# A change to a kernel

A Trainium2 kernel in raw Bass. Each change is traced through the code before it is run; then its result is given, and at the end why.

## The inputs

From the reference program:

~~~python
D_MODEL = 1024
BATCH = 1
SEQ = 128
DEPTH = 2
DEC_BATCH = 1
DEC_SEQ = 256
PAST_LEN = 128
GRID_W = 64
N_MIXERS = 2
N_HYENA_LAYERS = (DEPTH + 1) // 2
N_ATTN_LAYERS = DEPTH // 2
SHORT_CONV = 3
FILTER_HIDDEN = 64
N_BANDS = 16
POS_EMB_DIM = 1 + 2 * N_BANDS
DECAY_TARGET = 1e-2
FAST_DECAY_PCT = 0.3
SLOW_DECAY_PCT = 1.5
N_HEADS = 16
HEAD_DIM = D_MODEL // N_HEADS
WIN_ROWS = 8
WIN_COLS = 16
Q_BLOCK = 128
N_GROUPS = 4
EXPERTS_PER_GROUP = 4
N_EXPERTS = N_GROUPS * EXPERTS_PER_GROUP
TOP_K = 2
D_EXPERT = 512
DEEPNORM_ALPHA = (2 * DEPTH) ** 0.25
DEEPNORM_BETA = (8 * DEPTH) ** -0.25
LN_EPS = 1e-5
kernel_name = 'hybrid_hyena_natten_hmoe_diffusion_step'
~~~

The reference program's inputs, by name, type and shape:

~~~text
x_prompt: float32 [1, 128, 1024]
x_sample: float32 [1, 256, 1024]
cache_k: float32 [1, 1, 16, 128, 64]
cache_v: float32 [1, 1, 16, 128, 64]
c: float32 [1, 1024]
c_ctx: float32 [1024]
w_ada: float32 [2, 1024, 6144]
b_ada: float32 [2, 6144]
ln_g: float32 [2, 2, 1024]
ln_b: float32 [2, 2, 1024]
hy_w_in: float32 [1, 1024, 3072]
hy_b_in: float32 [1, 3072]
hy_conv_w: float32 [1, 3, 3072]
hy_conv_b: float32 [1, 3072]
hy_f_w1: float32 [1, 33, 64]
hy_f_b1: float32 [1, 64]
hy_f_w2: float32 [1, 64, 64]
hy_f_b2: float32 [1, 64]
hy_f_w3: float32 [1, 64, 2048]
hy_f_freq: float32 [1, 64]
hy_decay: float32 [1, 2048]
hy_d: float32 [1, 1024]
hy_w_out: float32 [1, 1024, 1024]
hy_b_out: float32 [1, 1024]
na_w_qkv: float32 [1, 1024, 3072]
na_b_qkv: float32 [1, 3072]
na_rpb: float32 [1, 16, 15, 31]
na_w_out: float32 [1, 1024, 1024]
na_b_out: float32 [1, 1024]
moe_w_group: float32 [2, 1024, 4]
moe_b_group: float32 [2, 4]
moe_w_expert: float32 [2, 1024, 16]
moe_b_expert: float32 [2, 16]
moe_w_up: float32 [2, 16, 1024, 1024]
moe_w_down: float32 [2, 16, 512, 1024]
~~~

## The kernel

This version passes the check below. Parts that the changes do not touch are left out, as marked.

~~~python
import itertools
import math
from contextlib import ExitStack
import numpy as np
import concourse.bass as bass
from concourse import mybir
D = 1024
KT = D // 128
PROMPT, SAMPLE = 128, 256
TOK = PROMPT + SAMPLE
TT = TOK // 128
COND = [0, 1, 1]
# ... lines 13 to 26 left out
SEQ_AT = [(0, PROMPT, 1), (PROMPT, TOK, PROMPT + 2)]
TOKENS_AT = [slice(1, 1 + PROMPT), *(slice(PROMPT + 2 + k, PROMPT + 2 + k + 255, 2) for k in range(2))]
NEG = -1.0e30
RING = 6
EXTRA = 5
ADA_W, IN_W, OUT_W, QKV_W = 12, 6, 2, 6
MOE_W = 3 * EXPERTS
COND_SEG = [("cond0", 0, 0), ("cond1", 0, 1), ("cond2", 0, 2), ("cond3", 0, 3), ("cond4", 0, 11),
            ("cond5", 1, 0), ("cond6", 1, 1), ("cond7", 1, 2), ("cond8", 1, 3), ("cond9", 0, 9)]
DOTS = [[4, 5, 6, 7, 8, 10], [4, 5, 6, 7, 8, 9, 10, 11]]
# ... lines 37 to 43 stand in the diff
W_AT, W_SLOT, W_COUNT, W_PREV = {}, [], [], []
def place_weights():
    free, held, last, loads = list(range(RING)), [], {}, {}
    for name in LOAD_ORDER:
        n = PIECES.get(name, 1)
        W_AT[name] = len(W_SLOT)
        if name.startswith("moe"):
            early = [RING + 1] if name == "moe0" else []
            turn = free[:-OUT_W] + early + free[-OUT_W:] + [s for s in (RING + 1, RING + 2, RING, RING + 3, RING + 4) if s not in early]
            slots = [turn[s % len(turn)] for s in range(MOE_W)]
# ... lines 54 to 69 left out
    return [(f"out{l}_00", 1), (f"out{l}_01", 1), (f"out{l}_10", 1), (f"xf{l}_0", 2), (f"out{l}_11", 1), (f"logit{l}_0", 1), (f"tok{l}_0", 2),
            (f"out{l}_20", 1), (f"xf{l}_1", 2), (f"out{l}_21", 1), (f"logit{l}_1", 1), (f"tok{l}_1", 2),
            (f"gf{l}", 1), (f"xf{l}_2", 2), (f"logit{l}_2", 1), (f"tok{l}_2", 2), (f"rank{l}", 1)]
G_AT = {}
_at = 0
for _name, _n in [("mlp0", 1), ("decay0", 1), ("decay1", 1), ("mlp1", 1), ("decay2", 1), ("decay3", 1),
                  ("cond0", 1), ("filt0", 4), ("cond0_sum", 1), ("cond1", 1), ("filt1", 4), ("cond1_sum", 1),
                  ("cond2", 1), ("filt2", 4), ("cond2_sum", 1), ("cond3", 1), ("cond3_sum", 1), ("xm0", 8),
                  *[p for s in range(IN_W) for p in ((f"in_{s}", 4), *([(f"filtK{q}", 4) for q in range(3)] if s == 0 else []))
                    if s < 5],
# ... lines 80 to 92 stand in the diff
    shift = 0
    for first, fixed, bank in (("out0_00", "xf0_2", 4), ("qk", "qk", 6), ("out1_00", "xf1_2", 4)):
        if g >= G_AT[first]:
            shift = bank - G_AT[fixed] % 8
    return (g + shift) % 8
V_ADA, V_CC, V_CS, V_BQK = 0, 96, 104, 112
V_BIN, V_CW, V_CB = 128, 152, 224
V_LNG, V_LNB = 248, 280
V_COLS = 312
MLP_W1, MLP_W2, MLP_COL = TOK, TOK + FH, TOK + 3 * FH
# ... lines 103 to 115 left out
def shape_constants():
# ... lines 117 to 125 left out
    cp, sp = tables(PROMPT)
# ... lines 127 to 129 left out
    for L in (PROMPT, SAMPLE):
        pos = np.arange(L, dtype=np.float32)[by_parity if L == SAMPLE else slice(None), None]
# ... lines 132 to 151 left out
def side_by_side(A, feat, cols):
# ... lines 153 to 161 left out
    for i, n in enumerate(("hy_f_b1", "hy_f_b2", "hy_f_freq")):
# ... lines 163 to 178 left out
def build(nc, A, y_prompt, y_sample, new_k, new_v):
# ... lines 180 to 184 left out
    with ctx:
# ... lines 186 to 191 left out
        RK = RTOK + 12288
# ... lines 193 to 237 left out
        rows_moe = at("rows_moe", [128, 3, D], RK + 8192)
# ... lines 239 to 264 left out
        order_key, order_rank, order_at, base_new = (at(n, [128, EXPERTS], RM + 3520 + 64 * i)
                                                     for i, n in enumerate(("order_key", "order_rank", "order_at", "base_new")))
# ... lines 267 to 308 left out
        mv = at("mv", [128, TT, 2], o); o += 32
        sd = at("sd", [128, 3, TT], o); o += 64
# ... lines 311 to 315 left out
        def sem(name):
            return ctx.enter_context(nc.semaphore(name))
        w_loaded = [sem(f"w_loaded{r}") for r in range(RING + EXTRA)]
        expert_done = [sem(f"expert_done{l}") for l in range(DEPTH)]
        group_ready = sem("group_ready")
        evacuated = [sem(f"evacuated{b}") for b in range(8)]
        first_in, x_in, filt_in, rows_in, rows_moe_in, moe_in, att_in, dft_in, skip_in, skip_ready = (
            sem(n) for n in ("first_in", "x_in", "filt_in", "rows_in", "rows_moe_in", "moe_in", "att_in", "dft_in", "skip_in", "skip_ready"))
        scond_ready, mod_ready, scond_zero = sem("scond_ready"), sem("mod_ready"), sem("scond_zero")
        cond_sum_ready = sem("cond_sum_ready")
        sb_ready, dot_done = sem("sb_ready"), sem("dot_done")
        ones_ready, in0_half, row_ready = sem("ones_ready"), sem("in0_half"), sem("row_ready")
        rows_landed = sem("rows_landed")
        marg_ready, mh_ready, decay_ready, taps_ready = (
            sem(n) for n in ("marg_ready", "mh_ready", "decay_ready", "taps_ready"))
        tap_ready = sem("tap_ready")
        mlp_in, dabs_in, hdif_ready = sem("mlp_in"), sem("dabs_in"), sem("hdif_ready")
        tmp_ready, Y_moved = sem("tmp_ready"), sem("Y_moved")
        mirror_ready = [sem(f"mirror_ready{h}") for h in range(2)]
        ftmp_ready, hsum_ready = sem("ftmp_ready"), sem("hsum_ready")
        guards_ready, z_ready, z_used, u_ready = (
            sem(n) for n in ("guards_ready", "z_ready", "z_used", "u_ready"))
        var_ready, sd_ready, mean_ready, norm_done, ln_done, dve_step = (
            sem(n) for n in ("var_ready", "sd_ready", "mean_ready", "norm_done", "ln_done", "dve_step"))
        ex_ready, ex_done, M_ready, nb_ready, idx_ready = (
            sem(n) for n in ("ex_ready", "ex_done", "M_ready", "nb_ready", "idx_ready"))
        s_ready, max_ready, p_ready, rden_ready, t_ready, pv_done, o_evac, bias_in, pad_ready = (
            sem(n) for n in ("s_ready", "max_ready", "p_ready", "rden_ready", "t_ready", "pv_done", "o_evac",
                             "bias_in", "pad_ready"))
        pt_ready = [sem(f"pt_ready{i}") for i in range(2)]
        scaled = [sem(f"scaled{i}") for i in range(2)]
        bias_in = [sem(f"bias_in{i}") for i in range(3)]
        kv_out, bv_in = sem("kv_out"), sem("bv_in")
# ... lines 349 to 355 stand in the diff
            moe_sems.append({n: sem(f"{n}{l}") for n in (
                "oh_pair", "oh_ready", "gathered", "picks_ready", "list_summed", "list_ready", "hot_ready", "picks_step", "rows_named", "rows_stored", "x_added", "rows0_in", "rows1_in", "xgT_ready", "up_ready", "sa_ready",
                "he_ready", "heT_ready", "y_ready", "y_step", "y3_ready", "oh_first_ready", "ohT_ready", "srow_ready", "combined")})
        block = ctx.enter_context(nc.Block())
        def whole_pairs(total):
            return (total >> 1) * 2 + 1
        def bank_at(t, o):
            return ps[2 + o][:, 256 * t:256 * t + 256] if t < 2 else ps[6 + o // 2][:, 256 * (o % 2):256 * (o % 2) + 256]
        def bank_spans(t):
# ... lines 365 to 370 stand in the diff
            return ring[W_SLOT[W_AT[f"sb{l}"]]]
        def rows_by_dve(l, p):
            return (len(DOTS[0]) if l == 1 else 0) + p + 1
        def wait_weights(eng, i):
            eng.wait_ge(w_loaded[W_SLOT[i]], 16 * W_COUNT[i])
        def wait_group(eng, g):
            eng.wait_ge(group_ready, g + 1)
        def wait_evacuated(eng, g):
            eng.wait_ge(evacuated[g % 8], g // 8 + 1)
        def wait_all_evacuated(eng, end):
# ... lines 381 to 383 left out
        def _(sp):
            def last_group(j):
                for seg, _, _ in COND_SEG:
                    if j == W_AT[seg]:
                        return G_AT[seg]
                for l in range(DEPTH):
                    if 0 <= j - W_AT[f"out{l}"] < OUT_W:
                        return G_AT[f"out{l}_2{j - W_AT[f'out{l}']}"]
                for s in range(IN_W):
                    if j == W_AT[f"in_{s}"]:
                        return G_AT[f"in_{s}"] + 3
                for s in range(QKV_W):
                    if j == W_AT[f"qkv_{s}"]:
                        return G_AT["qk"] + 4 * s + 3 if s < 4 else G_AT[f"v_{s - 4}2"]
            def wait_slot_free(i):
                j = W_PREV[i]
                if j is None:
                    return
                for l in range(DEPTH):
                    m = W_AT[f"moe{l}"]
                    if m <= j < m + MOE_W:
                        sp.wait_ge(expert_done[l], (j - m) // 3 + 1)
                        return
                    if j == W_AT[f"sb{l}"]:
                        sp.wait_ge(dot_done, rows_by_dve(l, len(DOTS[l]) - 1))
                        return
                    for r, n in enumerate(DOTS[l]):
# ... lines 411 to 414 left out
            def load(i, src, k):
                wait_slot_free(i)
                sp.dma_start(w_view(i, k, 4096 // k), src.rearrange("(k p) n -> p k n", p=128)
                             ).then_inc(w_loaded[W_SLOT[i]], 16)
            def load_biases():
                sp.wait_ge(ln_done, TT * 2)
# ... lines 421 to 425 left out
            def experts(l):
                up, down = A["moe_w_up"][l], A["moe_w_down"][l]
                first = W_AT[f"moe{l}"]
                def piece(i, src):
                    sp.dma_start(w_view(i, 4, 1024), src.rearrange("o (k p) n -> p (o k) n", p=128)
# ... lines 431 to 439 left out
                for i in range(MOE_W):
# ... lines 441 to 445 left out
                    if e < FIRST:
                        who = slice(e, e + 1)
# ... lines 448 to 462 left out
                    elif slot == RING:
                        sp.wait_ge(group_ready, G_AT[f"tok{l}_2"] + 2)
                        sp.wait_ge(ln_done, TT * (2 * l + 1))
# ... lines 466 to 471 left out
            def rows_after_experts(l):
                sp.wait_ge(expert_done[l], EXPERTS - 1)
                for src, r in ((A["ln_g"][l, 1], 1), (A["ln_b"][l, 1], 2)):
                    sp.dma_start(rows_moe[:, r, :], bass.AP(src.tensor, src.offset, [[0, 128], [1, D]])).then_inc(rows_moe_in, 16)
# ... lines 476 to 478 left out
            def load_named(name):
# ... lines 480 to 482 left out
                elif name == "in_0":
                    i = W_AT[name]
                    wait_slot_free(i)
                    for b, landed in enumerate((in0_half, w_loaded[W_SLOT[i]])):
# ... lines 487 to 512 left out
            for name in LOAD_ORDER[LOAD_ORDER.index("in_0"):LOAD_ORDER.index("out0")]:
# ... lines 514 to 517 left out
                    sp.dma_start(skip[0:1, :], bass.AP(A["hy_d"].tensor, A["hy_d"].offset, [[D, 1], [1, D]])).then_inc(skip_in, 16)
            for s in range(OUT_W):
                load(W_AT["out0"] + s, A["hy_w_out"][0][:, s * 512:(s + 1) * 512], 8)
            experts(0)
            for name in LOAD_ORDER[LOAD_ORDER.index("cond7"):LOAD_ORDER.index("out1")]:
                if name == "qkv_0":
                    rows_after_experts(0)
                load_named(name)
            for s in range(OUT_W):
                load(W_AT["out1"] + s, A["na_w_out"][0][:, s * 512:(s + 1) * 512], 8)
            experts(1)
# ... lines 529 to 539 stand in the diff
                sp.wait_ge(ln_done, 3 * TT + 3 + h)
                sp.dma_start(y_sample[0, 0:128, hs], x[:, 1, hs]).then_inc(y_out, 16)
            sp.wait_ge(y_out, 96)
        @block.gpsimd
        def _(pool):
            def row_to_all(dst, src, n):
                return pool.dma_start(dst, bass.AP(src.tensor, src.offset, [[0, 128], [1, n]]))
            for n in range(6):
                t, h = divmod(n, 2)
                pool.wait_ge(ftmp_ready, 2 * n + 2)
                nc.gpsimd.tensor_tensor(hdif[:, t, h * 512:(h + 1) * 512], ftmp[n % 2][:, 0, :], ftmp[n % 2][:, 1, :], ALU.subtract
# ... lines 551 to 558 left out
            def mirrored(r):
                hs = slice(0, 512)
                both = ((K[:, 0, r, hs], ALU.add), (Y[:, 2, r, hs], ALU.subtract))
                if r == 1:
                    both = ((K[:, 0, r, hs], ALU.subtract), (Y[:, 2, r, hs], ALU.add))
                for dst, op in both:
                    nc.gpsimd.tensor_tensor(dst, Y[:, 1, r, hs], Y[:, 2, r, hs], op).then_inc(mirror_ready[0], 1)
            for n in range(5):
                h, q = divmod(n, 3)
                hs = slice(h * 512, (h + 1) * 512)
                for r in range(2):
                    pool.wait_ge(tmp_ready, 2 * n + r + 1)
                    nc.gpsimd.tensor_tensor(Y[:, q, r, hs], Y[:, q, r, hs], ytmp[n % 2][:, r, :], (ALU.subtract, ALU.add)[r]
# ... lines 572 to 580 left out
            def moe_side(l):
# ... lines 582 to 587 left out
                pool.wait_ge(var_ready, TT * (2 * l + 1))
# ... lines 589 to 591 left out
                nc.gpsimd.tensor_tensor(x[:, 2, :], x[:, 2, :], row_beta[:], ALU.add).then_inc(ln_done, 1)
# ... lines 593 to 624 left out
                load_group(1, slice(1, 2), 1)
                load_group(2, slice(2, 3), 0)
# ... lines 627 to 639 left out
            pool.wait_ge(ln_done, TT * 2)
# ... lines 641 to 646 left out
                n = 128 if u < PAIRS else 384
                pool.wait_ge(rden_ready, u + 1)
                p = P[:, u % 3, 0, 0:n]
                nc.gpsimd.tensor_scalar_mul(p, p, den[:, 2 * u:2 * u + 1]).then_inc(scaled[0], 1)
            pool.wait_ge(o_evac, 6)
            pool.wait_ge(kv_out, 32)
            load_rows(1, A["na_b_out"])
            load_beta(1)
            moe_side(1)
            pool.wait_ge(rows_moe_in, 64)
# ... lines 657 to 665 stand in the diff
                if g >= 8:
                    wait_evacuated(pe, g - 8)
                return ps[bank_of(g)]
            def mm(out, lhsT, rhs, first=True, last=True):
                return nc.tensor.matmul(out, lhsT, rhs, start=first, stop=last)
            def cond_rows_of(k):
                name, l, n0 = COND_SEG[k]
                i = W_AT[name]
                out = bank(G_AT[name])
                wait_weights(pe, i)
                w = w_view(i, 8, 512)
                for j in range(KT):
                    q = slice(32 * (j % 4), 32 * (j % 4) + 32)
# ... lines 679 to 696 left out
            def transpose_tiles(name, src, count):
                for j in range(count):
                    out = bank(G_AT[name] + j)
                    for t in range(TT):
                        last = nc.tensor.transpose(out[:, t * 128:(t + 1) * 128], src[:, t, j * 128:(j + 1) * 128], ident[:])
                    last.then_inc(group_ready, 1)
            def turn_tile(name, src, t):
                for h in range(2):
                    out = bank(G_AT[name] + h)
                    for j in range(4):
                        last = nc.tensor.transpose(out[:, j * 128:(j + 1) * 128], src(4 * h + j, t), ident[:])
                    last.then_inc(group_ready, 1)
            def x_block(j, t):
                return x[:, t, j * 128:(j + 1) * 128]
            def to_tokens(name, src):
                for t in range(TT):
                    for h in range(2):
                        out = bank(G_AT[name] + 2 * t + h)
                        for j in range(4):
                            last = nc.tensor.transpose(out[:, j * 128:(j + 1) * 128], src(4 * h + j, t), ident[:])
# ... lines 717 to 723 left out
            def filter_taps(t):
                for h in range(2):
                    for d in range(2):
                        f = slice(d * FH, (d + 1) * FH)
# ... lines 728 to 750 left out
            def spectrum_into(out, q, h, cos_src, sin_src):
                cs = slice(h * 512, (h + 1) * 512)
                for r, src in enumerate((cos_src, sin_src)):
                    if q == 0:
                        last = mm(out[r][:, :], (Cp, Sp)[r], src[:, 0, cs])
                    else:
                        for k in range(2):
                            last = mm(out[r][:, :], (Cs, Ss)[r][:, k, (q - 1) * 128:q * 128], src[:, 1 + k, cs],
# ... lines 759 to 762 left out
            for s in range(IN_W):
# ... lines 764 to 782 left out
                if s == 0:
# ... lines 784 to 788 left out
                    for h in range(2):
                        cs = slice(h * 512, (h + 1) * 512)
                        for r, src in enumerate((hsum, hdif)):
                            for k in range(2):
                                mm(bank(G_AT[f"filtK{1 + h}"] + 2 * r + k)[:, :], (Cs, Ss)[r][:, k, 0:128], src[:, 1 + k, cs]
# ... lines 794 to 812 left out
            def prompt_back(j):
                out = bank(G_AT["inv"] + j)
                js = slice(j * 128, (j + 1) * 128)
                mm(out[:, 0:128], Y[:, 0, 0, js], Cpi, True, False)
                mm(out[:, 0:128], Y[:, 0, 1, js], Spi, False, True)
            def sample_back(j):
                out = ps[bank_of(G_AT["inv"] + j)]
                js = slice(j * 128, (j + 1) * 128)
                for part, src in enumerate((K[:, 0, :, js], Y[:, 2, :, js])):
                    cols_of = slice(128 * part, 128 * part + 128)
                    for r in range(2):
                        last = mm(out[:, 128 + 128 * part:256 + 128 * part], src[:, r, :], (Ci, Si)[r][:, cols_of], r == 0, r == 1)
# ... lines 825 to 837 left out
            def project_out(l, src):
                def half(t, h):
# ... lines 840 to 843 left out
                    for k in range(KT):
                        last = mm(out[:, :], src[:, k, t * 128:(t + 1) * 128], w[:, k, :], k == 0, k == KT - 1)
                    last.then_inc(group_ready, 1)
                def turn(t):
                    for h in range(2):
                        out = bank(G_AT[f"xf{l}_{t}"] + h)
                        pe.wait_ge(norm_done, 2 * TT * 2 * l + 2 * t + h + 1)
                        for j in range(4):
                            last = nc.tensor.transpose(out[:, j * 128:(j + 1) * 128], x_block(4 * h + j, t), ident[:])
# ... lines 853 to 860 left out
                def rows_of(t):
                    turn_tile(f"tok{l}_{t}", lambda j, t: hT[:, j, t * 128:(t + 1) * 128], t)
# ... lines 863 to 887 left out
            def moe(l):
# ... lines 889 to 897 left out
                pe.wait_ge(ln_done, TT * 2 * l + 2)
# ... lines 899 to 1000 left out
                pe.wait_ge(ln_done, TT * 2 * l + 3)
# ... lines 1002 to 1010 left out
                    nb, total = nb_next, nb + total
                total = whole_pairs(total)
                pe.wait_ge(S["ohT_ready"], total + 1)
                combine_last(total)
            project_out(0, yT)
            moe(0)
            cond_rows_of(7)
            cond_rows_of(8)
            cond_sum_of(7)
            cond_sum_of(8)
# ... lines 1021 to 1029 stand in the diff
                for k in ks:
                    last = mm(out[:, :], hT[:, k, t * 128:(t + 1) * 128], w[:, k, :], k == 0, k == KT - 1)
# ... lines 1032 to 1049 stand in the diff
                w = w_view(i, 8, 512)
# ... lines 1051 to 1059 stand in the diff
            wait_weights(pe, W_AT["qkv_5"])
            for t in range(TT):
                bank(G_AT[f"v_1{t}"])
                value_steps(1, t, range(KT))
            wait_all_evacuated(pe, G_AT["v_10"])
            for h in range(2):
                out = bank(G_AT["kctx"] + h)
                for j in range(4):
                    last = nc.tensor.transpose(out[:, j * 128:(j + 1) * 128], kT[:, 4 * h + j, 0:128], ident[:])
                last.then_inc(group_ready, 1)
# ... lines 1070 to 1075 left out
            def scores(u):
# ... lines 1077 to 1080 left out
                d = [slice(DH * i, DH * i + DH) for i in range(2)]
# ... lines 1082 to 1091 left out
            def flip(u):
# ... lines 1093 to 1097 left out
                for i in range(2):
                    for c in range(1 if u < PAIRS else 3):
                        cs = slice(c * 128, (c + 1) * 128)
                        last = nc.tensor.transpose(ps[4 + i][:, cs], P[:, u % 3, i, cs], ident[:])
                last.then_inc(t_ready, 1)
            def weigh(u):
# ... lines 1104 to 1110 left out
                for c, val in enumerate(values):
                    for i in range(2):
                        hs = slice((2 * j + i) * DH, (2 * j + i + 1) * DH)
# ... lines 1114 to 1127 left out
        def _(act):
# ... lines 1129 to 1132 left out
            def cond_rows_copied(k):
                name, l, n0 = COND_SEG[k]
                g = G_AT[name]
                wait_group(act, g)
                nc.scalar.activation(arow_at[l][:, n0 % 2, :], ps[bank_of(g)][:, :], ACT.Copy).then_inc(evacuated[g % 8], 1)
            def cond_sum_copied(k):
                name, l, n0 = COND_SEG[k]
                g = G_AT[f"{name}_sum"]
                wait_group(act, g)
                nc.scalar.activation(mod[l][:, 4 * n0:4 * n0 + 4, :].rearrange("p f c -> p (f c)"), ps[bank_of(g)][:, 0:8],
                                     ACT.Copy).then_inc(evacuated[g % 8], 1)
# ... lines 1144 to 1152 left out
            cond_rows_copied(0)
            decays(1)
            cond_sum_copied(0)
            decays(2)
            cond_rows_copied(1)
            cond_sum_copied(1)
            cond_rows_copied(2)
            cond_sum_copied(2)
            cond_rows_copied(3)
            cond_sum_copied(3)
# ... lines 1163 to 1169 left out
            def modulate_odd(name, l, shift, scale, dst=hT):
                for j in range(1, KT, 2):
                    g = G_AT[name] + j
                    wait_group(act, g)
                    for c, (a, b) in enumerate(((0, PROMPT), (PROMPT, TOK))):
# ... lines 1175 to 1192 left out
            for n in range(24):
# ... lines 1194 to 1209 left out
                if n == 19:
                    cond_rows_copied(9)
            cond_sum_copied(9)
            cond_rows_copied(4)
# ... lines 1214 to 1220 left out
            cond_sum_copied(4)
            cond_rows_copied(5)
            cond_sum_copied(5)
            cond_rows_copied(6)
            cond_sum_copied(6)
            for n in range(4):
                g = G_AT["gm0"] + n
                wait_group(act, g)
                if n == 2:
                    act.wait_ge(mirror_ready[1], 1)
                nc.scalar.activation(gate[:, n // 2, (n % 2) * 512:(n % 2 + 1) * 512], ps[bank_of(g)][:, :], ACT.Copy
                                     ).then_inc(evacuated[g % 8], 1)
            def normalize(n, t):
# ... lines 1234 to 1243 stand in the diff
                    if len(spans) == 2 or i % 2 == 1:
                        ins.then_inc(norm_done, 1)
            def modulate_upper(name, l, shift, scale, t):
                g = G_AT[name] + 1
                wait_group(act, g)
                c = COND[t]
                for j in range(4):
                    last = nc.scalar.activation(hT[:, 4 + j, t * 128:(t + 1) * 128], ps[bank_of(g)][:, j * 128:(j + 1) * 128], ACT.Identity,
                                                bias=mod[l][:, shift + 4 + j, c:c + 1], scale=mod[l][:, scale + 4 + j, c:c + 1])
                last.then_inc(evacuated[g % 8], 1)
# ... lines 1254 to 1260 left out
            def moe(l):
                S = moe_sems[l]
                normalize(2 * l, 0)
                modulate_upper(f"xf{l}_0", l, 24, 32, 0)
                rows_of(l, 0)
                normalize(2 * l, 1)
                modulate_upper(f"xf{l}_1", l, 24, 32, 1)
                normalize(2 * l, 2)
                modulate_upper(f"xf{l}_2", l, 24, 32, 2)
# ... lines 1270 to 1279 left out
                    nc.scalar.activation(sa[:], ps[0][:, 0:128], ACT.Silu).then_inc(S["sa_ready"], 1)
                act.wait_ge(spread_ready, l + 1)
                for k in range(2):
                    nc.scalar.activation(pos_all[:, k, :], ps[6 + k][:, 0:TOK], ACT.Copy).then_inc(spread_evac, 1)
                act.wait_ge(nb_ready, l + 1)
                total = act.value_load(NBi[0:1, NB_ALL:NB_ALL + 1], min_val=EXPERTS, max_val=MAX_BLOCKS)
                gated(0)
                with act.Fori(1, whole_pairs(total)) as g:
                    gated(g)
                nc.scalar.activation(sd[:, 1, 0:1], credit[:, 7:8], ACT.Sqrt)
# ... lines 1290 to 1314 stand in the diff
            act.wait_ge(eps_ready, 1)
            act.wait_ge(mod_ready, 3)
            moe(0)
            condition_rows(1)
            for j in range(KT):
                g = G_AT["qk"] + KT + j
                wait_group(act, g)
                nc.scalar.activation(kT[:, j, :], ps[bank_of(g)][:, 0:TOK], ACT.Identity,
                                     bias=VT[:, V_BQK + KT + j:V_BQK + KT + j + 1]).then_inc(evacuated[g % 8], 1)
            for h in range(2):
                wait_evacuated(act, G_AT[f"v_{h}0"])
# ... lines 1326 to 1336 left out
            def exponentials(u):
                for i in range(2):
                    m = slice(2 * u + i, 2 * u + i + 1)
# ... lines 1340 to 1364 left out
        def _(dve):
            v = nc.vector
            steps = [0]
            def link(ins):
                steps[0] += 1
                ins.then_inc(dve_step, 1)
                dve.wait_ge(dve_step, steps[0])
# ... lines 1372 to 1418 left out
            for n in range(2):
                g = G_AT[f"mlp{n}"]
                wait_group(dve, g)
                p = slice(0, FH * (n + 1))
# ... lines 1423 to 1435 left out
            for t in range(TT):
                dve.wait_ge(decay_ready, t + 1)
                for h in range(2):
                    n = 2 * t + h
                    hs = slice(h * 512, (h + 1) * 512)
# ... lines 1441 to 1455 left out
            def sample_spectrum(h):
                hs = slice(h * 512, (h + 1) * 512)
                for r in range(2):
# ... lines 1459 to 1463 left out
                    v.tensor_tensor(odd, a, b, ALU.subtract).then_inc(evacuated[g % 8], 1)
            cond_done(0, 0, 16, G_AT["cond3_sum"] + 1)
            v.memset(credit[:, 3:4], 0.0).then_inc(mod_ready, 1)
            def modulate_even(name, l, shift, scale, dst=hT):
                for j in range(0, KT, 2):
                    g = G_AT[name] + j
                    wait_group(dve, g)
                    for c, (a, b) in enumerate(((0, PROMPT), (PROMPT, TOK))):
# ... lines 1472 to 1503 left out
            for n in range(6):
                h, q = divmod(n, 3)
                hs = slice(h * 512, (h + 1) * 512)
# ... lines 1507 to 1519 left out
                if n == 5:
                    dve.wait_ge(tmp_ready, 2 * n + 2)
                    for r in range(2):
                        link(v.tensor_tensor(Y[:, q, r, hs], Y[:, q, r, hs], ytmp[n % 2][:, r, :], (ALU.subtract, ALU.add)[r]))
            dve.wait_ge(Y_moved, 10)
            for r in range(2):
                hs = slice(512, 1024)
                ops = ((ALU.add, ALU.subtract), (ALU.subtract, ALU.add))[r]
# ... lines 1528 to 1535 left out
            v.memset(credit[:, 4:5], 0.0).then_inc(mod_ready, 1)
            for j in range(KT):
                g = G_AT["inv"] + j
                wait_group(dve, g)
                v.tensor_tensor(yT[:, j, 0:PROMPT], ps[bank_of(g)][:, 0:PROMPT], x0T[:, j, 1:1 + PROMPT], ALU.mult)
                v.tensor_tensor(yT[:, j, PROMPT:].rearrange("p (m s) -> p s m", s=2),
                                ps[bank_of(g)][:, PROMPT:TOK].rearrange("p (s m) -> p s m", s=2),
                                x0T[:, j, PROMPT + 2:PROMPT + 2 + SAMPLE].rearrange("p (m s) -> p s m", s=2), ALU.mult
                                ).then_inc(evacuated[g % 8], 1)
            def spread_of(n, t, spans):
# ... lines 1546 to 1552 stand in the diff
            def affine_g(t, r):
                link(v.tensor_tensor(x[:, t, :], x[:, t, :], r[:, 1, :], ALU.mult))
            def affine_b(t, beta):
                v.tensor_tensor(x[:, t, :], x[:, t, :], beta, ALU.add).then_inc(ln_done, 1)
            def modulate_lower(name, l, shift, scale, t, half=0):
                g = G_AT[name] + half
                wait_group(dve, g)
                c = COND[t]
                for j in range(4):
                    f = 4 * half + j
                    last = v.tensor_scalar(hT[:, f, t * 128:(t + 1) * 128], ps[bank_of(g)][:, j * 128:(j + 1) * 128],
                                           mod[l][:, scale + f, c:c + 1], mod[l][:, shift + f, c:c + 1], ALU.mult, ALU.add)
                last.then_inc(evacuated[g % 8], 1)
# ... lines 1566 to 1572 left out
            def residual(l):
# ... lines 1574 to 1584 left out
                def add_projection(t):
                    for h in range(OUT_W):
                        g = G_AT[f"out{l}_{t}{h}"]
                        hs = slice(h * 512, (h + 1) * 512)
# ... lines 1589 to 1594 left out
                    center(2 * l, t)
                for t in range(TT):
# ... lines 1597 to 1599 left out
                    modulate_lower(f"xf{l}_{t}", l, 24, 32, t)
# ... lines 1601 to 1608 left out
            def first_of(dst, src, top):
                link(v.tensor_tensor(sc4[:], src, top.unsqueeze(2).to_broadcast([128, TT, 4]), ALU.is_equal))
# ... lines 1611 to 1613 left out
            def moe(l):
# ... lines 1615 to 1629 left out
                for k, oh in enumerate((o1, o2)):
# ... lines 1631 to 1635 left out
                link(v.tensor_tensor(ex[:, 0:12].rearrange("p (t g) -> p t g", t=TT), gl,
                                     mx[:, 0, :].unsqueeze(2).to_broadcast([128, TT, 4]), ALU.subtract))
                v.tensor_tensor(ex[:, 12:15], mx[:, 2, :], mx[:, 1, :], ALU.subtract).then_inc(ex_ready, 1)
# ... lines 1639 to 1642 left out
                link(v.reciprocal(wk[:, 0, :], mx[:, 3, :]))
# ... lines 1644 to 1652 left out
                link(v.tensor_tensor(nbase[:, 16:32], t96[:, 0, :], nbase[:, 0:16], ALU.subtract))
# ... lines 1654 to 1665 left out
                def turned(src):
                    v.transpose(xgT[:].rearrange("p m s -> p (m s)"), src).then_inc(S["xgT_ready"], 1)
# ... lines 1668 to 1674 left out
                link(v.scalar_tensor_tensor(out=order_key[:], in0=blocks, scalar=float(EXPERTS), in1=iota, op0=ALU.mult, op1=ALU.subtract))
# ... lines 1676 to 1689 left out
                link(v.tensor_tensor(base_new[:], base_new[:], nbase[:, 16:32], ALU.subtract))
# ... lines 1691 to 1713 left out
                link(v.tensor_tensor(nbs[:, NB_CUM:NB_CUM + EXPERTS], t96[:, 0, :], nbs[:, 0:16], ALU.subtract))
# ... lines 1715 to 1723 left out
                def group(g, b, count):
# ... lines 1725 to 1748 left out
                    v.tensor_tensor(yv[:], yv[:], y3[:, 0, :], ALU.subtract).then_inc(S["y_step"], 1)
                    dve.wait_ge(S["y_step"], g * 6 + 5)
                    v.tensor_copy(y3[:, 1, :], yv[:]).then_inc(S["y_step"], 1)
                    dve.wait_ge(S["y_step"], g * 6 + 6)
                    v.tensor_tensor(y3[:, 2, :], yv[:], y3[:, 1, :], ALU.subtract).then_inc(S["y3_ready"], 1)
                group(0, 1, 1)
                group(1, 0, 1)
                with dve.Fori(1, total >> 1) as i:
                    group(i * 2, 1, i + 1)
                    group(i * 2 + 1, 0, i + 1)
# ... lines 1759 to 1794 stand in the diff
                wait_group(dve, g)
                v.tensor_scalar(qT[:, j, :], ps[bank_of(g)][:, 0:TOK], VT[:, V_BQK + j:V_BQK + j + 1], DH ** -0.5,
                                ALU.add, ALU.mult).then_inc(evacuated[g % 8], 1)
                for r in (2 * j, 2 * j + 1):
                    dot_row(1, r)
            for r in range(2 * KT, DOT_ROWS[1]):
                dot_row(1, r)
            cond_done(1, 16, 48, None)
            v.memset(credit[:, 4:5], 0.0).then_inc(mod_ready, 1)
            for t in range(TT):
                values(1, t)
            for c, name in enumerate(("gm1a", "gm1b")):
# ... lines 1807 to 1825 left out
            def reciprocals(u):
                dve.wait_ge(p_ready, 2 * u + 2)
                v.reciprocal(den[:, 2 * u:2 * u + 2], den[:, 2 * u:2 * u + 2]).then_inc(rden_ready, 1)
# ... lines 1829 to 1842 left out
            for n in range(units + 4):
                if n < units:
                    maximum(n)
                if 0 <= n - 1 < units:
                    reciprocals(n - 1)
                if 0 <= n - 2 < units:
                    turned(n - 2)
                if n >= 4 and n % 4 == 3:
                    heads_out(n // 4 - 1)
            dve.wait_ge(o_evac, 6)
# ... lines 1853 to 1872 stand in the diff
        "na_w_qkv", "na_b_qkv", "na_rpb", "na_w_out", "na_b_out",
        "moe_w_group", "moe_b_group", "moe_w_expert", "moe_b_expert", "moe_w_up", "moe_w_down"]
_OUTS = [("y_prompt", (1, PROMPT, D)), ("y_sample", (1, SAMPLE, D)),
         ("new_k", (1, 1, HEADS, PROMPT, DH)), ("new_v", (1, 1, HEADS, PROMPT, DH))]
def kernel(**inputs):
    import concourse.bacc as _bacc
    from concourse.bass_utils import run_bass_kernel_spmd as _run
    nc = _bacc.Bacc("TRN2", target_bir_lowering=False, num_devices=1)
    arrays = {n: np.ascontiguousarray(inputs[n]) for n in _INS}
    arrays["na_bias"] = neighbour_bias(arrays.pop("na_rpb")[0])
    arrays["cache_kT"] = np.ascontiguousarray(arrays.pop("cache_k")[0, 0].transpose(0, 2, 1).reshape(D, PAST))
    tables, feat, cols = shape_constants()
    arrays.update(tables)
    arrays.update(side_by_side(arrays, feat, cols))
# ... lines 1887 to 1894 left out
~~~

## The check

Each version is built for the chip and then run in the instruction-level simulator with its race detector on. The run must end, and the outputs must be finite and agree with the reference within bounds. A version can fail by a data race, a semaphore race, a deadlock, NaN or inf, wrong values, a read of memory that it has not written, or a refusal by the build. The simulator fills memory that was never written with NaN and refuses most reads of bytes that still belong to an earlier tile.

## Change 1, to the kernel above

~~~diff
--- before.py
+++ after.py
@@ -37,7 +37,7 @@
 DOT_ROWS = [4 * len(pieces) for pieces in DOTS]
 LOAD_ORDER = ["cond0", "cond1", "cond2", "cond3", "in_0", "sb0", "dot0_4", "in_1", "dot0_5", "dot0_6", "in_2", "dot0_7", "in_3", "dot0_8",
               "in_4", "cond9", "cond4", "in_5", "dot0_10", "cond5", "cond6", "out0", "moe0", "cond7", "cond8",
-              "sb1", "qkv_4", "dot1_4", "qkv_0", "dot1_5", "qkv_1", "dot1_6", "dot1_7", "qkv_2", "dot1_8", "dot1_9", "qkv_3", "dot1_10", "dot1_11",
+              "qkv_4", "sb1", "dot1_4", "qkv_0", "dot1_5", "qkv_1", "dot1_6", "dot1_7", "qkv_2", "dot1_8", "dot1_9", "qkv_3", "dot1_10", "dot1_11",
               "qkv_5", "out1", "moe1"]
 LAST_DOTS = [f"dot{l}_{DOTS[l][-1]}" for l in range(DEPTH)]
 PIECES = {"out0": OUT_W, "out1": OUT_W, "moe0": MOE_W, "moe1": MOE_W}
@@ -80,13 +80,14 @@
                   ("cond9", 1), ("in_5", 4), ("cond9_sum", 1), ("cond4", 1),
                   ("ut", 6), ("cond4_sum", 1), ("cond5", 1), *[(f"dft{n}", 2) for n in range(6)], ("cond5_sum", 1),
                   ("cond6", 1), ("gm0", 4), ("cond6_sum", 1), ("inv", 8), *ending(0),
-                  ("cond7", 1), ("cond8", 1), ("cond7_sum", 1), ("cond8_sum", 1), ("xm1_0", 2), ("xm1_1", 2), ("v_00", 1), ("xm1_2", 2), ("v_01", 1), ("v_02", 1),
+                  ("cond7", 1), ("cond8", 1), ("cond7_sum", 1), ("cond8_sum", 1), ("xm1_2", 2), ("xm1_0", 2), ("v_02", 1), ("xm1_1", 2), ("v_00", 1), ("v_01", 1),
                   ("qk", 16), ("v_10", 1), ("v_11", 1), ("v_12", 1), ("kctx", 2), ("gm1a", 2), ("gm1b", 2), *ending(1)]:
     G_AT[_name] = _at
     _at += _n
+LAST_ORDER = (2, 0, 1)
 APART = {G_AT[f"cond{k}{part}"]: k - 7 for k in (7, 8) for part in ("", "_sum")}
-APART.update({G_AT[name] + h: 2 * t + h for t, name in enumerate(("xm1_0", "xm1_1", "xm1_2")) for h in range(2)})
-APART.update({G_AT[f"v_0{t}"]: t for t in range(3)})
+APART.update({G_AT[f"xm1_{t}"] + h: 2 * n + h for n, t in enumerate(LAST_ORDER) for h in range(2)})
+APART.update({G_AT[f"v_0{t}"]: n for n, t in enumerate(LAST_ORDER)})
 def bank_of(g):
     if g in APART:
         return APART[g]
@@ -349,7 +350,7 @@
         spread_ready, spread_evac, wk_ready, acc_ready, eye_ready, eps_ready = (
             sem(n) for n in ("spread_ready", "spread_evac", "wk_ready", "acc_ready", "eye_ready", "eps_ready"))
         row_scaled = sem("row_scaled")
-        y_out, prompt_scaled, prompt_done = sem("y_out"), sem("prompt_scaled"), sem("prompt_done")
+        y_out, tile2_scaled, tile2_done = sem("y_out"), sem("tile2_scaled"), sem("tile2_done")
         token_rows = [nc.dram_tensor(f"token_rows{l}", [4 * TOK, D // 4], f32).ap() for l in range(DEPTH)]
         moe_sems = []
         for l in range(DEPTH):
@@ -365,6 +366,8 @@
             if t < 2:
                 return [(bank_at(t, o), slice(256 * o, 256 * o + 256)) for o in range(4)]
             return [(ps[6 + h][:, :], slice(512 * h, 512 * h + 512)) for h in range(2)]
+        def norm_place(n, t):
+            return TT * n + (t if n % 2 == 0 else LAST_ORDER.index(t)) + 1
         def w_view(i, k, n):
             return ring[W_SLOT[i]][:, :].rearrange("p (k n) -> p k n", k=k)
         def cond_rows(l):
@@ -529,11 +532,11 @@
             rows_after_experts(1)
             for h in range(2):
                 hs = slice(h * 512, (h + 1) * 512)
-                sp.wait_ge(ln_done, 3 * TT + 1 + h)
+                sp.wait_ge(tile2_done, h + 1)
                 sp.dma_start(y_sample[0, 128:256, hs], x[:, 2, hs]).then_inc(y_out, 16)
             for h in range(2):
                 hs = slice(h * 512, (h + 1) * 512)
-                sp.wait_ge(prompt_done, h + 1)
+                sp.wait_ge(ln_done, 3 * TT + 1 + h)
                 sp.dma_start(y_prompt[0, :, hs], x[:, 0, hs]).then_inc(y_out, 16)
             for h in range(2):
                 hs = slice(h * 512, (h + 1) * 512)
@@ -657,9 +660,9 @@
             for h in range(2):
                 hs = slice(h * 512, (h + 1) * 512)
                 pool.wait_ge(norm_done, 2 * TT * 3 + h + 1)
-                nc.gpsimd.tensor_tensor(x[:, 0, hs], x[:, 0, hs], rows_moe[:, 1, hs], ALU.mult).then_inc(prompt_scaled, 1)
-                pool.wait_ge(prompt_scaled, h + 1)
-                nc.gpsimd.tensor_tensor(x[:, 0, hs], x[:, 0, hs], rows_moe[:, 2, hs], ALU.add).then_inc(prompt_done, 1)
+                nc.gpsimd.tensor_tensor(x[:, 2, hs], x[:, 2, hs], rows_moe[:, 1, hs], ALU.mult).then_inc(tile2_scaled, 1)
+                pool.wait_ge(tile2_scaled, h + 1)
+                nc.gpsimd.tensor_tensor(x[:, 2, hs], x[:, 2, hs], rows_moe[:, 2, hs], ALU.add).then_inc(tile2_done, 1)
         @block.tensor
         def _(pe):
             def bank(g):
@@ -1021,9 +1024,9 @@
             for k in (7, 8):
                 wait_evacuated(pe, G_AT[f"cond{k}_sum"])
             pe.wait_ge(norm_done, 2 * TT + 2)
+            turn_tile("xm1_2", x_block, 2)
+            pe.wait_ge(norm_done, 2 * TT + 4)
             turn_tile("xm1_0", x_block, 0)
-            pe.wait_ge(norm_done, 2 * TT + 4)
-            turn_tile("xm1_1", x_block, 1)
             def value_steps(h, t, ks):
                 w = w_view(W_AT[f"qkv_{4 + h}"], 8, 512)
                 out = ps[bank_of(G_AT[f"v_{h}{t}"])]
@@ -1032,18 +1035,18 @@
                 if k == KT - 1:
                     last.then_inc(group_ready, 1)
             wait_weights(pe, W_AT["qkv_4"])
-            wait_evacuated(pe, G_AT["xm1_0"])
-            value_steps(0, 0, range(4))
+            wait_evacuated(pe, G_AT["xm1_2"])
+            value_steps(0, 2, range(4))
             pe.wait_ge(norm_done, 2 * TT + 6)
-            wait_evacuated(pe, G_AT["xm1_0"] + 1)
-            turn_tile("xm1_2", x_block, 2)
-            value_steps(0, 0, range(4, KT))
+            wait_evacuated(pe, G_AT["xm1_2"] + 1)
+            turn_tile("xm1_1", x_block, 1)
+            value_steps(0, 2, range(4, KT))
+            for h in range(2):
+                wait_evacuated(pe, G_AT["xm1_0"] + h)
+            value_steps(0, 0, range(KT))
             for h in range(2):
                 wait_evacuated(pe, G_AT["xm1_1"] + h)
             value_steps(0, 1, range(KT))
-            for h in range(2):
-                wait_evacuated(pe, G_AT["xm1_2"] + h)
-            value_steps(0, 2, range(KT))
             for s in range(4):
                 i = W_AT[f"qkv_{s}"]
                 wait_weights(pe, i)
@@ -1051,9 +1054,9 @@
                 for f in range(4):
                     out = bank(G_AT["qk"] + 4 * s + f)
                     if s == 0 and f >= 2:
-                        wait_evacuated(pe, G_AT[f"v_0{f - 2}"])
+                        wait_evacuated(pe, G_AT[f"v_0{LAST_ORDER[f - 2]}"])
                     elif s == 1 and f == 0:
-                        wait_evacuated(pe, G_AT["v_02"])
+                        wait_evacuated(pe, G_AT[f"v_0{LAST_ORDER[2]}"])
                     for k in range(KT):
                         last = mm(out[:, 0:TOK], w[:, k, f * 128:(f + 1) * 128], hT[:, k, :], k == 0, k == KT - 1)
                     last.then_inc(group_ready, 1)
@@ -1234,10 +1237,10 @@
                 deviation(n, t)
                 center_tile(n, t)
             def deviation(n, t):
-                act.wait_ge(var_ready, TT * n + t + 1)
+                act.wait_ge(var_ready, norm_place(n, t))
                 nc.scalar.activation(sd[:, 0, t:t + 1], mv[:, t, 1:2], ACT.Sqrt, bias=credit[:, 7:8]).then_inc(sd_ready, 1)
             def center_tile(n, t):
-                act.wait_ge(mean_ready, TT * n + t + 1)
+                act.wait_ge(mean_ready, norm_place(n, t))
                 spans = [(x[:, t, hs], hs) for hs in (slice(0, 512), slice(512, 1024))] if n % 2 == 0 else bank_spans(t)
                 for i, (src, cs) in enumerate(spans):
                     ins = nc.scalar.activation(x[:, t, cs], src, ACT.Identity, bias=sd[:, 2, t:t + 1], scale=sd[:, 0, t:t + 1])
@@ -1290,25 +1293,21 @@
                 act.wait_ge(acc_ready, l + 1)
                 if l == 0:
                     cond_rows_copied(7)
+                deviation(2 * l + 1, 2)
+                center_tile(2 * l + 1, 2)
+                if l == 0:
+                    cond_rows_copied(8)
                 deviation(2 * l + 1, 0)
                 if l == 0:
-                    cond_rows_copied(8)
+                    cond_sum_copied(7)
+                    cond_sum_copied(8)
                 deviation(2 * l + 1, 1)
-                if l == 0:
-                    cond_sum_copied(7)
                 center_tile(2 * l + 1, 0)
-                if l == 0:
-                    cond_sum_copied(8)
-                    center_tile(2 * l + 1, 1)
-                    deviation(2 * l + 1, 2)
-                    center_tile(2 * l + 1, 2)
-                else:
-                    deviation(2 * l + 1, 2)
-                    center_tile(2 * l + 1, 1)
+                center_tile(2 * l + 1, 1)
                 if l == 0:
                     act.wait_ge(mod_ready, 5)
+                    modulate_upper("xm1_0", 1, 0, 8, 0)
                     modulate_upper("xm1_1", 1, 0, 8, 1)
-                    modulate_upper("xm1_2", 1, 0, 8, 2)
                 for b in range(2):
                     act.wait_ge(S[f"rows{b}_in"], ((total >> 1) + 1) * 16)
                 nc.scalar.activation(sd[:, 1, 0:1], credit[:, 7:8], ACT.Copy).then_inc(rows_landed, 1)
@@ -1546,7 +1545,7 @@
                 link(v.bn_aggr(mv[:, t, :], st[:, t, 0:spans, :].rearrange("p a b -> p (a b)")))
                 v.memset(credit[:, 6:7], 0.0).then_inc(var_ready, 1)
             def center(n, t):
-                dve.wait_ge(sd_ready, TT * n + t + 1)
+                dve.wait_ge(sd_ready, norm_place(n, t))
                 link(v.reciprocal(sd[:, 0, t:t + 1], sd[:, 0, t:t + 1]))
                 v.tensor_scalar(sd[:, 2, t:t + 1], mv[:, t, 0:1], sd[:, 0, t:t + 1], -1.0, ALU.mult, ALU.mult
                                 ).then_inc(mean_ready, 1)
@@ -1759,36 +1758,36 @@
                 with dve.Fori(total >> 1, (total + 1) >> 1) as i:
                     group(i * 2, 1, i + 1)
                 dve.wait_ge(acc_ready, l + 1)
-                for t in range(TT):
+                for t in LAST_ORDER:
                     spans = bank_spans(t)
                     for i, (src, _) in enumerate(spans):
                         link(v.bn_stats(st[:, t, i, :], src))
+                        if t == 0 and i == 1:
+                            center(2 * l + 1, 2)
                     spread_of(2 * l + 1, t, len(spans))
-                    if t == 1:
-                        center(2 * l + 1, 0)
-                        center(2 * l + 1, 1)
+                center(2 * l + 1, 0)
+                center(2 * l + 1, 1)
                 if l == 0:
                     cond_done(1, 0, 16, G_AT["cond8_sum"] + 1)
                     v.memset(credit[:, 4:5], 0.0).then_inc(mod_ready, 1)
-                    center(2 * l + 1, 2)
             residual(0)
             moe(0)
+            modulate_lower("xm1_2", 1, 0, 8, 2)
+            modulate_lower("xm1_2", 1, 0, 8, 2, 1)
             modulate_lower("xm1_0", 1, 0, 8, 0)
-            modulate_lower("xm1_0", 1, 0, 8, 0, 1)
             modulate_lower("xm1_1", 1, 0, 8, 1)
-            modulate_lower("xm1_2", 1, 0, 8, 2)
             def values(h, t):
                 g = G_AT[f"v_{h}{t}"]
                 hs = slice(h * 512, (h + 1) * 512)
                 wait_group(dve, g)
                 v.tensor_tensor(tok[:, t, hs], ps[bank_of(g)][:, :], bv[:, hs], ALU.add).then_inc(evacuated[g % 8], 1)
             dve.wait_ge(rows_moe_in, 32)
-            for t in range(TT):
+            for t in LAST_ORDER:
                 wait_group(dve, G_AT[f"xm1_{t}"] + 1)
                 affine_g(t, rows_moe)
                 affine_b(t, rows_moe[:, 2, :])
             dve.wait_ge(bv_in, 16)
-            for t in range(TT):
+            for t in LAST_ORDER:
                 values(0, t)
             for j in range(KT):
                 g = G_AT["qk"] + j
@@ -1853,20 +1852,12 @@
             residual(1)
             moe(1)
             dve.wait_ge(rows_moe_in, 64)
-            for src, hs in bank_spans(2):
-                link(v.scalar_tensor_tensor(out=x[:, 2, hs], in0=src, scalar=mv[:, 2, 0:1], in1=rows_moe[:, 1, hs],
-                                            op0=ALU.subtract, op1=ALU.mult))
-            dve.wait_ge(sd_ready, TT * 3 + 3)
-            link(v.reciprocal(sd[:, 0, 2:3], sd[:, 0, 2:3]))
-            for h in range(2):
-                hs = slice(h * 512, (h + 1) * 512)
-                v.scalar_tensor_tensor(out=x[:, 2, hs], in0=x[:, 2, hs], scalar=sd[:, 0, 2:3], in1=rows_moe[:, 2, hs],
-                                       op0=ALU.mult, op1=ALU.add).then_inc(ln_done, 1)
-            for h in range(2):
-                hs = slice(h * 512, (h + 1) * 512)
-                dve.wait_ge(norm_done, 2 * TT * 3 + 2 + h + 1)
-                link(v.tensor_tensor(x[:, 1, hs], x[:, 1, hs], rows_moe[:, 1, hs], ALU.mult))
-                v.tensor_tensor(x[:, 1, hs], x[:, 1, hs], rows_moe[:, 2, hs], ALU.add).then_inc(ln_done, 1)
+            for t in range(2):
+                for h in range(2):
+                    hs = slice(h * 512, (h + 1) * 512)
+                    dve.wait_ge(norm_done, 2 * TT * 3 + 2 * t + 2 + h + 1)
+                    link(v.tensor_tensor(x[:, t, hs], x[:, t, hs], rows_moe[:, 1, hs], ALU.mult))
+                    v.tensor_tensor(x[:, t, hs], x[:, t, hs], rows_moe[:, 2, hs], ALU.add).then_inc(ln_done, 1)
 _INS = ["x_prompt", "x_sample", "cache_k", "cache_v", "c", "c_ctx", "w_ada", "b_ada", "ln_g", "ln_b",
         "hy_w_in", "hy_b_in", "hy_conv_w", "hy_conv_b", "hy_f_w1", "hy_f_b1", "hy_f_w2", "hy_f_b2", "hy_f_w3",
         "hy_f_freq", "hy_decay", "hy_d", "hy_w_out", "hy_b_out",
~~~

### Trace

1. Hunks in diff order.
 - `LOAD_ORDER`: `qkv_4` now precedes `sb1`; ring slots and `w_loaded` counts may move.
 - `G_AT`/`APART`: groups become xm1_2, xm1_0, v_02, xm1_1, v_00, v_01; banks 0 to 5 are reassigned through `LAST_ORDER = (2, 0, 1)`.
 - Semaphores: `prompt_scaled`/`prompt_done` become `tile2_scaled`/`tile2_done`.
 - `norm_place(n, t)`: count index for `var_ready`, `sd_ready` and `mean_ready`.
 - SP stores: tile 2 waits on `tile2_done`, tile 0 on `ln_done`.
 - Pool tail: final affine on `x[:, 2]` instead of `x[:, 0]`.
 - PE: turns and value steps run 2, 0, 1; the qk waits follow `LAST_ORDER`.
 - ACT: deviations and centers are reordered; modulate_upper now handles xm1_0 and xm1_1.
 - DVE: statistics run in order 2, 0, 1, centers are moved, the modulates, affines and values are reordered, and the final affine covers tiles 0 and 1.

2. Load order. The slot choice for `qkv_4` and `sb1` is in left-out lines of `place_weights`. `load` calls `wait_slot_free(i)`, which uses `W_PREV`, so printed waits follow the computed slots. The residue cannot be settled from the print, and no verdict is drawn from it.

3. Can `norm_place` misnumber a count? For n = 1, tile 2 gives 3+0+1 = 4, tile 0 gives 5, tile 1 gives 6. DVE calls `spread_of` in order 2, 0, 1, so `var_ready` reaches 4, 5, 6 in that order. ACT calls deviation 2, 0, 1, giving `sd_ready` 4, 5, 6. DVE centers 2, 0, 1, giving `mean_ready` 4, 5, 6. For n = 0 the old t+1 remains. For n = 2 the values are 7 to 9, for n = 3 they are 10 to 12; tile 2's center now also runs at l = 1, so all twelve increments exist. The counts agree.

4. Can ACT and DVE block each other? DVE does stats of tile 2 (`var_ready` 4), two spans of tile 0, then `center(1, 2)`, waiting for `sd_ready` 4. ACT supplies that after `var_ready` 4 and `cond_rows_copied(7)`. ACT's `center_tile(1, 2)` needs `mean_ready` 4, which DVE then gives. DVE goes on to `var_ready` 5 and 6, ACT to `sd_ready` 5 and 6, and the centers of tiles 0 and 1 follow. The cond sums wait only for PE, which needs the copied rows of 7 and 8, already issued by ACT ahead of them. No cycle appears.

5. `norm_done` counts. `center_tile` increments twice per tile: two spans with one increment each for t = 2, and spans i = 1 and 3 for t < 2. At n = 1 tile 2 gives 7, 8; tile 0 gives 9, 10; tile 1 gives 11, 12. PE waits for 8, then turns xm1_2; for 10, then xm1_0; for 12, then xm1_1. The SBUF source `x` is complete for every turn.

6. Banks of those turns. Let a = `G_AT["xm1_2"]`. `APART` gives xm1_2 banks 0 and 1, xm1_0 banks 2 and 3, xm1_1 banks 4 and 5. Banks 0 and 1 last held cond7_sum and cond8_sum, closed by `wait_evacuated(pe, G_AT[f"cond{k}_sum"])`.

7. Who still owns banks 2 and 3 when xm1_0 is turned? `bank_at(t, o)` returns `ps[2 + o][:, 256 * t:256 * t + 256]` for t < 2. So each of banks 2 to 5 holds tile 0 in columns 0:256 and tile 1 in columns 256:512. Tile 2 is in banks 6 and 7.
 ACT's order is `center_tile(2 * l + 1, 0)` then `center_tile(2 * l + 1, 1)`. The second reads `ps[2][:, 256:512]`, `ps[3][:, 256:512]`, then banks 4 and 5, and only its increments bring `norm_done` to 11 and 12.
 PE executes `pe.wait_ge(norm_done, 2 * TT + 4)`, value 10, then `turn_tile("xm1_0", x_block, 0)`. Its four transposes with h = 0 write columns 0:512 of bank 2; those with h = 1 write 0:512 of bank 3. At value 10 only tiles 2 and 0 have been centered.

8. Could another wait cover tile 1's read? `bank(g)` adds `wait_evacuated(pe, g - 8)`. For g = a+2 that is group a-6, and for g = a+3 it is a-5; cond7 is a-4, so both lie in `ending(0)`, at its last groups (tok0_2's second and rank0). Those precede the expert result. The cond sum waits precede ACT's centers of tiles 0 and 1 in ACT's stream. DVE's `bn_stats` of tile 1 is ordered, since ACT passes `deviation(1, 1)` at `var_ready` 6 before centering tile 0. ACT's own `center_tile(1, 1)` is not: nothing PE waits on follows it until `norm_done` 12, which stands after the write.
 The before version turned tile 0 into banks 0 and 1 at count 8, and put tile 1 into banks 2 and 3 only at count 10, when both tiles had been read. The new order keeps the bank sequence although count 10 now means tiles 2 and 0. The overlap is in bytes, columns 256:512 of banks 2 and 3, as well as in bank and quadrant. The Trainium skill's PSUM page says that TensorE and ScalarE on one bank × quadrant at once raise a collision, and that a semaphore must guard them by bank. ACT may read transposed `x` instead of tile 1's sum.

9. Value groups. PE's increments after xm1_0 are xm1_1's two, then v_02, while the numbering puts v_02 at a+4 and xm1_1 at a+5, a+6. DVE's `modulate_lower("xm1_1")` waits for a+6, reached after both xm1_1 turns. ACT's upper half waits for a+7. DVE passes `wait_group(dve, G_AT["xm1_1"] + 1)`, a+7, before `values(0, 2)`, so all three increments are in. v_02 enters bank 0 after xm1_2's first half is evacuated, v_00 enters bank 1 after its second, and v_01 enters bank 2 after xm1_0's. The qk groups start at bank 6: f = 2 and 3 meet banks 0 and 1 after v_02 and v_00, and s = 1, f = 0 meets bank 2 after v_01. These close.

10. Tail. At n = 3, `norm_done` is 19, 20 for tile 2, which Pool awaits as `2 * TT * 3 + h + 1`; DVE waits for 21 to 24 for tiles 0 and 1. `ln_done` starts at 9, so tile 0 gives 10, 11 and tile 1 gives 12, 13, matching SP's `3 * TT + 1 + h` and `3 * TT + 3 + h`. Pool's operands are all SBUF, so its lack of a PSUM port is not touched. Six stores give `y_out` 96.

11. Ranking. Steps 7 and 8 leave PE writes to banks 2 and 3 unordered against ACT's reads of tile 1 in the same bytes, on every schedule, since no wait exists. The counts and the tail hold and no deadlock was found. Wrong values could follow from the same fault, but the race detector should meet the unordered pair first. The forecast is a data race in PSUM at the `xm1_0` turn.

Verdict before the run: it fails with a data race (chance of passing: 4 in 100).

### Result

The version failed with a data race.

~~~text
PsumBankConflict: PSUM bank conflict (core 0): PE WRITE(bank2) and the earlier Activation READ(bank2) both use PSUM bank 2, partitions 0-31, and nothing orders them: the earlier instruction is Activation instruction #201 and engine PE is only synchronized with Activation instructions through #200.
Prior Instruction I-8589 : ACT Activation wait:S[mean_ready]>=6 out=[dt.float32@x_155_set+1024:[[3072, 128], [1, 256]]] in=[dt.float32@bank2_set+256:[[512, 128], [1, 256]], dt.float32@sd_168_set+7:[[9, 128], [1, 1]], dt.float32@sd_168_set+1:[[9, 128], [1, 1]], 0] func=ActivationFunctionType.Identity 
Current Instruction I-4994 :  PE Matmult wait:S[evacuated1]>=17 out=[dt.float32@bank2_set:[[512, 128], [1, 128]]] in=[dt.float32@first_161_set+312:[[448, 128], [1, 128]], dt.float32@x_155_set:[[3072, 128], [1, 128]]] start_tensor_calc=True stop_tensor_calc=True is_transpose=True tile_size=(128, 128) tile_position=(0, 0) 
~~~

## Trying a fix

Steps 7 and 8 found this. Activation #201 reads `bank2_set+256` into `x_155_set+1024` under `mean_ready` 6: tile 1's centering. The PE transpose writes bank 2, ordered only through #200. The `xm1_0` turn must wait for `norm_done` 12; re-banking would also disturb the qk banks.

~~~diff
--- before.py
+++ after.py
@@ -1026,5 +1026,5 @@
             pe.wait_ge(norm_done, 2 * TT + 2)
             turn_tile("xm1_2", x_block, 2)
-            pe.wait_ge(norm_done, 2 * TT + 4)
+            pe.wait_ge(norm_done, 2 * TT + 6)
             turn_tile("xm1_0", x_block, 0)
             def value_steps(h, t, ks):
~~~

At count 12 both tiles sharing banks 2 to 5 have been centered, so the turns of `xm1_0` and `xm1_1` follow every such read; tile 2 is still turned first at 8. ACT reaches 12 without needing the `xm1_0` turn, so no cycle arises, and the later equal wait is harmless. The remaining risk is a fault hidden so far, in the moved load of `qkv_4` or in the tail at l = 1; the printed counts there agree. Chance of passing: 84 in 100.

The patched version failed with a data race.

~~~text
RaceCondition: Single-core race (core 0)
WRITE(ring2_51) without proper synchronization with prior op READ(ring2_51) which is PE instruction #3543, but this WRITE is only synchronized with PE instructions through #3534. The current op is SDMA packets on HWDGE queue of SP (qSPDynamicHW) engines 0,1,2,3,4,5,6,7,8,9,10,11,12,13,14,15 (#91 on engine 0).
Prior Instruction I-5027 :  PE Matmult wait:S[evacuated2]>=18 out=[dt.float32@bank1_set:[[512, 128], [1, 512]]] in=[dt.float32@ring2_51_set:[[4096, 128], [1, 512]], dt.float32@hT_60_set:[[3072, 128], [1, 128]]] start_tensor_calc=True stop_tensor_calc=False tile_size=(128, 128) tile_position=(0, 0) 
[cut]
~~~

### A second try, on top of the first

The first fault is gone; this one was hidden behind it. The prior op, a PE matmul, reads `ring2_51` and writes `bank1_set`. `v_00` has bank 1, so this is `value_steps(0, 0, ...)` reading `qkv_4`. The SP DMA overwriting that slot is ordered only through PE #3534, the matmul being #3543; the message is cut there. `last_group` gives `G_AT["v_02"]` for `qkv_4`. With a = `G_AT["xm1_2"]`, change 1 moved that from a+8 to a+4, so the likely wait for a+5 passes while `v_00` (a+7) and `v_01` (a+8) still need the weights. The regrouping in `G_AT` set it off. The repair must return the highest value group of the half: `v_01` for `qkv_4`, `v_12` for `qkv_5`, whose order is unchanged. Mending `last_group` serves whatever load takes the slot.

~~~diff
--- before.py
+++ after.py
@@ -398,5 +398,5 @@
                 for s in range(QKV_W):
                     if j == W_AT[f"qkv_{s}"]:
-                        return G_AT["qk"] + 4 * s + 3 if s < 4 else G_AT[f"v_{s - 4}2"]
+                        return G_AT["qk"] + 4 * s + 3 if s < 4 else max(G_AT[f"v_{s - 4}{t}"] for t in range(TT))
             def wait_slot_free(i):
                 j = W_PREV[i]
~~~

The maximum is a+8, the number the passing version waited on, and PE raises `group_ready` to a+9 only with the last matmul of `v_01`, after every read of `qkv_4`. PE reaches that point on modulates that precede DVE's wait for `rows_moe_in`, so SP's later wait closes no cycle. `qkv_5` keeps `v_12`. What remains is a further hidden fault in a left-out consumer or in the tail. Chance of passing: 86 in 100.

The patched version passed the check.

The run confirms that the check passes with both patches, though the patched version was not run on a chip; the `last_group` hunk was not tested alone. They cure both races. Given up is the `xm1_0` turn, with the first `v_02` steps behind it, before tile 1 is centered. "re-banking would also disturb the qk banks" is false: PE waits for both `xm1_0` halves before `v_00`, ahead of qk. The `APART` table is another place to mend: banks 6 and 7, whose tile 2 sums are read by count 8, could take that turn. The first try's "the printed counts there agree" is false for `qkv_4`, since `last_group` still named `v_02`. The line in which SP waits on `last_group` is left out, so the wait for a+5 is inferred. The second message fits it: the first `xm1_1` half raises `group_ready` to a+5, and the four transposes of the second half and the last four `v_02` matmuls stand between it and the first `v_00` matmul, which makes that matmul #3543 if the half ends at #3534. So the old wait did not even cover the last `v_02` steps.

## Why change 1 failed

Before the change, count 10 also guarded banks 2 and 3, but tiles 0 and 1 were centered first. The deciding rule is the first message's and the Trainium skill's PSUM page: TensorE and ScalarE on one bank × quadrant need ordering, even at disjoint columns. By that page, overlap on a chip raises PSUM_COLLISION and corrupts reads, so the results on a chip can be wrong.

The second race has its own rule: a load into a ring slot must be ordered after the last matmul that reads the weights there. `v_02` was the last value group of its half before the change, so naming it covered `v_00` and `v_01`.

The trace in hindsight. Steps 7 and 8 decided the first failure: count 10 was matched to tiles 2 and 0, and banks 2 and 3 to tile 1's unread columns.

Step 2 is false where it says "so printed waits follow the computed slots". The slots are computed, but the printed `last_group` names the last reader by tile number, and the new group order left `v_02` ahead of `v_00` and `v_01`. The second run shows that a later load does reuse the slot too early. Step 11's "The counts" that hold do not include this one.

The counts of steps 3, 5, 9 and 10 recount correctly, and the patched version passed with those of steps 3, 9 and 10 untouched. Of the waits in step 5, the one before the `xm1_0` turn is now 12.

To carry over. When tiles are reprocessed in a new order but keep a positional bank table, recheck for each bank which tiles' unread sums it still holds when the guarding count is reached. Recheck too any helper that names the last reader by tile number.
